# A change to a kernel

A Trainium2 kernel in raw Bass. Each change is traced through the code before it is run; then its result is given, and at the end why.

## The inputs

From the reference program:

~~~python
D_MODEL = 1024
BATCH = 1
SEQ = 512
DEPTH = 2
HEAD_DIM = 64
N_MEM = 256
MEM_HEADS = 4
CROSS_WIDTH = MEM_HEADS * HEAD_DIM
MIX_WIDTH = 12 * HEAD_DIM
ATTN_WIDTH = MIX_WIDTH + CROSS_WIDTH
EPS = 1e-6
NEG = -1e30
MLA_HEADS = 12
MLA_Q_RANK = 384
MLA_KV_RANK = 256
MLA_NOPE = 64
MLA_ROPE = 32
MLA_V = 64
MLA_QK = MLA_NOPE + MLA_ROPE
ROPE_THETA = 10000.0
Q_BLOCK = 128
MLA_IN = MLA_Q_RANK + MLA_KV_RANK + MLA_ROPE + CROSS_WIDTH
SWA_Q_HEADS = 12
SWA_KV_HEADS = 4
SWA_GROUP = SWA_Q_HEADS // SWA_KV_HEADS
WINDOW = 128
SWA_IN = (SWA_Q_HEADS + 2 * SWA_KV_HEADS) * HEAD_DIM + CROSS_WIDTH
D_FF = 4 * D_MODEL
N_MLA_LAYERS = (DEPTH + 1) // 2
N_SWA_LAYERS = DEPTH // 2
DEPTH_2 = 1
CONV_WIDTH_A = D_MODEL // 2
CONV_K = 3
N_HEADS = 8
N_KV_GROUPS = 2
HEADS_PER_GROUP = N_HEADS // N_KV_GROUPS
ATTN_WIDTH_2 = N_HEADS * HEAD_DIM
KV_WIDTH = N_KV_GROUPS * HEAD_DIM
CMP_BLOCK = 32
CMP_STRIDE = 16
SEL_BLOCK = 64
N_SEL = 16
WINDOW_2 = 512
N_NSA_BRANCH = 3
D_FF_2 = 2816
def setup_inputs(seed=0):
    out = dict(first_inputs(seed))
    for name, value in second_inputs(seed + 1).items():
        if name != "x":
            out[name + "_2"] = value
    return out
def setup_inputs(seed=0):
    import zlib
    import numpy as np
    out = dict(_drawn_inputs(seed))
    spreads = {}
    factors = {'attn_norm_g': 5.722,
     'mem_norm_g': 8.0,
     'mla_q_norm_g': 8.0,
     'mla_kv_norm_g': 8.0,
     'swa_sinks': 21.64,
     'norm1_g_2': 3.039,
     'q_norm_g_2': 31.841,
     'k_norm_g_2': 32.543,
     'cmp_k_pe_2': 23.021,
     'cmp_v_pe_2': 31.632,
     'norm2_g_2': 14.154,
     'ffn_conv_b_2': 20.921}
    for name, (base, spread) in spreads.items():
        noise = np.random.default_rng([zlib.crc32(name.encode()), seed]).standard_normal(out[name].shape)
        drawn = base * np.exp(spread * noise) if base else spread * noise
        out[name] = __import__('jax').numpy.asarray(drawn.astype(out[name].dtype))
    for name, factor in factors.items():
        out[name] = (out[name] * factor).astype(out[name].dtype)
    return out
~~~

## The kernel

This version passes the check below. Parts that the changes do not touch are left out, as marked.

~~~python
import math
from contextlib import ExitStack
import numpy as np
import concourse.bass as bass
from concourse import mybir
F32 = mybir.dt.float32
F32R = mybir.dt.float32r
I32 = mybir.dt.int32
ALU = mybir.AluOpType
ACT = mybir.ActivationFunctionType
AXX = mybir.AxisListType.X
P = 128
S = 512
NT = S // P
D = 1024
KD = D // P
NMEM = 256
EPS = 1e-6
MASKED = 1e30
HD = 64
NH = 12
# ... lines 22 to 25 left out
NROPE, FIRST_Q = NH * ROPE // P, 14
NKV = 4
NH2 = 8
NG = 2
CMP = 32
NCMP = (S - CMP) // (CMP // 2) + 1
CH = 8
NCH = 4
FF2 = 22
FF2P = 24
RING = 4
AHEAD = 3
TURN_LAG, VALUE_LAG = 5, 7
CHANNELS, LAST_V = 8, 23
NGATE = 3 * NH2
# ... lines 41 to 50 left out
    at, out = 0, {}
# ... lines 52 to 59 left out
GAIN, NGAIN = columns([
# ... lines 61 to 65 left out
        self.steps, self.tile0, self.out0 = {}, {}, {}
# ... lines 67 to 69 left out
        self.steps[name] = [(self.tiles + t, c, w, k, self.outs + o) for t, c, w, k, o in steps]
# ... lines 71 to 75 left out
        for i, (t, _, _, _, o) in enumerate(every):
# ... lines 77 to 83 left out
        at = 0
        for name, steps in self.steps.items():
# ... lines 86 to 130 left out
NORMS = [("in0", KD), ("mem", KD), ("c_kv", KKV), ("c_q", KQ), ("mlp0", KD), ("in1", KD), ("mlp1", KD),
         ("final", KD), ("norm1", KD), ("norm2", KD)]
NORM_NO = {name: i for i, (name, _) in enumerate(NORMS)}
# ... lines 134 to 136 left out
    if norm in ("final", "norm1"):
# ... lines 138 to 144 left out
    step = fn(1) - fn(0)
# ... lines 146 to 150 left out
    def step(self, ins):
        ins.then_inc(self.sem, 1)
        self.n += 1
    def wait(self):
        self.eng.wait_ge(self.sem, self.more + self.n)
    def then(self, ins):
        self.step(ins)
        self.wait()
# ... lines 159 to 170 left out
def program(nc, stream, gains, consts, x, mem, pos_rows, pos_cols, cmp_w1, cmp_w2, out):
    plan = PLAN
    ctx = ExitStack()
    with ctx:
        def tensor(stack, name, shape, dt=F32):
            row = 4 * math.prod(shape[1:])
            return stack.enter_context(nc.sbuf_tensor(name, shape, dt, align_bytes=32 if row % 2048 else 2048))
        X = tensor(ctx, "X", [P, KD, S])
# ... lines 179 to 183 left out
        ACC = tensor(ctx, "ACC", [P, S])
        SQ = tensor(ctx, "SQ", [P, S])
        TMP = tensor(ctx, "TMP", [P, 2, S])
# ... lines 187 to 190 left out
        GV = tensor(ctx, "GV", [P, NGAIN])
        GF = tensor(ctx, "GF", [P, KD])
        SM = tensor(ctx, "SM", [P, 54])
        POSI = tensor(ctx, "POSI", [P, 2, NT], I32)
        UNUSED = tensor(ctx, "UNUSED", [P, 1])
        VAR, STD, RCOL, POSQ = SM[:, 0:4], SM[:, 4:8], SM[:, 8:12], SM[:, 12:16]
        LEAST, SUM, RS = SM[:, 16:24], SM[:, 24:32], SM[:, 32:40]
        SINK, CB = SM[:, 40:52], SM[:, 52:54]
        RMEM, RKV, RQ = SM[:, 16:20], SM[:, 20:24], SM[:, 24:28]
        BANK = [ctx.enter_context(nc.psum_tensor(f"bank{i}", [P, S], F32)) for i in range(8)]
        with ExitStack() as block1:
# ... lines 202 to 232 left out
            with ExitStack() as swa:
# ... lines 234 to 236 left out
                V1 = tensor(swa, "V1", [P, NT, NKV * HD])
                DIST = tensor(swa, "DIST", [P, NT, 2 * P])
                BIAS = tensor(swa, "BIAS", [P, 2, NT, 2 * P + 1])
# ... lines 240 to 253 stand in the diff
                    KNL = tensor(q_k_v, "KNL", [P, 2, NG, S], F32R)
                    VN = tensor(q_k_v, "VN", [P, NT, 2 * P])
                    VC = tensor(q_k_v, "VC", [P, 4, P])
                    PROB2 = tensor(q_k_v, "PROB2", [P, 2, S])
                    PT2 = tensor(q_k_v, "PT2", [P, 2, S])
                    W2 = tensor(q_k_v, "W2", [P, HD])
                    H1 = tensor(q_k_v, "H1", [P, 64])
                    PEW = tensor(q_k_v, "PEW", [P, 2, HD])
                    UP = tensor(q_k_v, "UP", [P, S + 2])
                    KC = tensor(q_k_v, "KC", [HD, 64])
                    KCT = tensor(q_k_v, "KCT", [HD, 2, 64])
                    KB = tensor(q_k_v, "KB", [P, NG, 64])
                    HS = tensor(q_k_v, "HS", [P, NT, NH])
                    CS = tensor(q_k_v, "CS", [P, 3, 32])
                    GATE = tensor(q_k_v, "GATE", [P, NT, NGATE])
                    NRCOL = POSQ
                PROBW = W1[:].rearrange("p j x h -> p (j x h)").rearrange("p (a n) -> p a n", n=S)
                PC, PCT = KCS[:, 0, :, :], KCS[:, 1, :, :]
# ... lines 272 to 282 left out
        def signal(name):
            if name not in signals:
                signals[name] = ctx.enter_context(nc.semaphore(name))
            return signals[name]
        raw_in = [signal(f"raw_in{j}") for j in range(RING)]
        hi_done, lo_done = signal("hi_done"), signal("lo_done")
        products_done = signal("products_done")
        drained = signal("drained")
# ... lines 291 to 295 left out
        diag_done, scale_done = signal("diag_done"), signal("scale_done")
        scale_used = signal("scale_used")
        def const(name, a=0, n=1):
            return CT[:, CONST[name] + a:CONST[name] + a + n]
        def gain(name, j=0):
            if name == "final_norm1":
                return GF[:, j:j + 1]
            return GV[:, GAIN[name] + j:GAIN[name] + j + 1]
        IDENT, ONES, TRI = const("ident", 0, P), const("ones", 0, P), const("tri", 0, S)
        def blk(t, n=1):
            return slice(t * P, (t + n) * P)
# ... lines 307 to 361 left out
        TURNED = {name: [(o + 3) % RING, 4, 7] for name, o in AFTER.items()}
        for units, _, _ in ATTENTION.values():
            h = 0
# ... lines 365 to 382 stand in the diff
            return TMP[:, 1, :] if norm in ("in0", "mem") and m % 2 else SQ
        def squares_sum(norm):
            return TMP[:, 1, :] if norm == "norm1" else ACC
        block = ctx.enter_context(nc.Block())
        @block.sync
        def _(sp):
            def load(n, slot, source):
                if not (isinstance(n, int) and n < RING):
                    sp.wait_ge(lo_done, n - RING + 1)
# ... lines 392 to 449 left out
        def _(pe):
# ... lines 451 to 485 left out
            def sums(norm, tokens=S, bank=4):
                def step():
                    pe.wait_ge(added, squares_end(norm))
                    for t in range(tokens // P):
                        ins = pe.matmul(BANK[bank][:, t:t + 1], squares_sum(norm)[:, blk(t)], ONES[:, 0:1],
                                        start=True, stop=True)
                    ins.then_inc(sums_done, 1)
                return step
            def scales(norm, tokens=S, diagonal=ACC, bank=5):
                def step():
                    n = NORM_NO[norm]
                    if n:
                        pe.wait_ge(scale_used, n - (norm == "norm1"))
                    pe.wait_ge(diag_done, n + 1)
                    pe.matmul(BANK[bank][:, 0:tokens], ONES, diagonal[:, 0:tokens], start=True, stop=True
                              ).then_inc(scale_done, 1)
                return step
# ... lines 503 to 611 left out
            dense(lambda _: plan.steps["mem"], 0, operand(MH_, ML_), n_tok=NMEM,
                  token_major={2: 0, 3: 1, 6: 0, 7: 1},
                  ready=lambda o, k, i: (signal("mem_lo"), k + 1, k),
                  after={0: [scales("c_kv")], 1: [rotate_key], 3: [sums("c_q")], 5: [scales("c_q")]})
            def rotate_query(r):
                def step():
                    pe.wait_ge(drained, plan.out0["up0"] + FIRST_Q + r + 1)
                    if r >= 2:
                        pe.wait_ge(signal("q0_rotated_read"), r - 1)
                    else:
                        pe.wait_ge(signal("key_ready"), 1)
                    pe.matmul(BANK[6 + r % 2][:], const("rot_mla", 0, P), TMP[:, r % 2, :], start=True, stop=True
                              ).then_inc(signal("q0_rotated"), 1)
                return step
            dense(lambda _: plan.steps["up0"], 0,
# ... lines 627 to 629 left out
                  after={FIRST_Q + r + 1: [rotate_query(r)] for r in range(NROPE)})
# ... lines 631 to 634 left out
            dense(lambda _: plan.steps["in1"], 0, operand(XH, XL), token_major={2 + b: b for b in range(NT)},
                  ready=lambda o, k, i: (signal("in1_x_lo"), k + 1, k),
                  after={0: [sums("in1")], 1: [scales("in1")]})
            attention("swa", (drained, plan.out0["wo1"]), (signal("column_zeroed"), len(SCORES["swa"])),
                      (signal("split_lo"), SPLIT_AT["in2"] - 2))
            dense(lambda _: plan.steps["wo1"], 0, operand(XH, XL), ready=heads_ready("swa"),
                  released=signal("wo1_operand_read"))
# ... lines 642 to 658 stand in the diff
                    pe.wait_ge(signal("w_cmp_in"), 32)
                    for j in range(16):
                        pe.matmul(BANK[4][:, 0:4 * NCMP].rearrange("p (x g n) -> p x g n", x=2, g=NG),
                                  W1[:, j, :, :].rearrange("p x h -> p (x h)"), KCS[:, :, :, 2 * j:2 * j + 16 * (NCMP - 1) + 1:16],
                                  start=j == 0, stop=j == 15)
                    pe.wait_ge(signal("positions_weighted"), 2)
                    ins = pe.matmul(BANK[4][:, 128:129], PEW[:].rearrange("p x h -> p (x h)"), ONES[:, 0:1], start=True, stop=True)
                    ins.then_inc(signal("cmp_hidden"), 1)
                elif step == 2:
                    pe.wait_ge(signal("cmp_silu"), 2)
                    pe.matmul(BANK[4][0:HD, 256:256 + 2 * NCMP], W2[0:HD, :], H1[0:HD, 0:2 * NCMP], start=True, stop=True)
                    for g in range(NG):
                        ins = pe.matmul(BANK[4][0:NCMP, 320 + HD * g:320 + HD * (g + 1)],
                                        H1[HD:P, g * NCMP:(g + 1) * NCMP], W2[HD:P, :], start=True, stop=True)
                    ins.then_inc(signal("cmp_out"), 1)
                else:
# ... lines 675 to 682 stand in the diff
                for half in range(2):
                    for b in (2 * half, 2 * half + 1):
                        for pair in range(NH2 // 2):
                            at = b % 2 * 256 + pair * 64
# ... lines 687 to 689 left out
            def cmp_turn():
                pe.wait_ge(signal("cmp_weighted"), 2)
                for g, bank in ((0, BANK[7]), (1, BANK[6])):
                    for b in range(NT):
                        ins = pe.transpose(bank[:, blk(b)], PC[:, b // 2, (b % 2 * NG + g) * P:(b % 2 * NG + g + 1) * P],
# ... lines 695 to 705 stand in the diff
            attention("nsa", meanwhile={4: cmp_turn})
            pe.wait_ge(signal("ya_lo"), 4)
            def merge_operand(o, k):
# ... lines 709 to 719 left out
            dense(ffn_part, 0, operand(XH, XL), ready=lambda o, k, i: (signal("norm2_x_lo"), k + 1, k),
                  after={0: [sums("norm2")], 1: [scales("norm2")]})
# ... lines 722 to 726 left out
        def _(act):
# ... lines 728 to 736 left out
            def keep_ahead(o, tiles=AHEAD):
                while ahead[0] <= min(plan.out_tile[o] + tiles, plan.tiles - 1):
                    n = ahead[0]
                    hi_part(lambda c: n, 0)
                    ahead[0] += 1
# ... lines 742 to 746 left out
            def split_q(ready, src, dst):
                act.wait_ge(*ready)
                for half in range(2):
                    rows = slice(HD * half, HD * half + HD)
                    ins = act.activation(dst[rows, half, :], src[rows, :], ACT.Copy)
                ins.then_inc(signal("split_hi"), 1)
            def split_k(ready, src, dst):
                act.wait_ge(*ready)
                for half in range(2):
                    for to in range(2):
                        ins = act.activation(dst[HD * to:HD * to + HD, half, :], src[HD * half:HD * half + HD, :],
                                             ACT.Copy)
                ins.then_inc(signal("split_hi"), 1)
# ... lines 760 to 919 left out
            for o in range(6, FIRST_Q):
# ... lines 921 to 925 left out
                act.activation(V0[:, b, first:first + n], BANK[(up0 + o) % RING][:, 0:n], ACT.Copy,
                               scale=RKV[:, b:b + 1]).then_inc(drained, 1)
# ... lines 928 to 945 left out
            for o in range(14):
                keep_ahead(in1 + o)
                if 1 <= o < 3:
                    split_k((drained, in1 + o), PROB1[:, o - 1, :], K1H[:, 2 * (o - 1):2 * o, :])
                elif 7 <= o < 13:
                    split_q((drained, in1 + o), PROB1[:, (o - 5) % 4, :], Q1[:, 2 * (o - 7):2 * (o - 6), :])
# ... lines 952 to 1028 stand in the diff
                for g, bank in ((0, BANK[7]), (1, BANK[6])):
                    act.wait_ge(signal("cmp_turned"), g + 1)
                    act.activation(PCT[:, g, :], bank[:], ACT.Copy).then_inc(signal("cmp_copied"), 1)
            attention("nsa", {5: cmp_copy, 12: lambda: keep_ahead(mo)})
            for m in range(KD):
                for g in range(2):
                    keep_ahead(mo + 4 * m + g)
                    act.wait_ge(drained, mo + 4 * m + g + 1)
                    act.activation(TMP[:, g, :], TMP[:, g, :], ACT.Sigmoid).then_inc(signal("merge_gate"), 1)
# ... lines 1038 to 1063 left out
        def _(dve):
            own = Order(dve, signal("dve_own"))
            def add_square(norm, m, tokens=S):
                g, sq, total = square_no(norm, m), squares_of(norm, m), squares_sum(norm)
                dve.wait_ge(squared, g + 1)
                if m == 0:
                    ins = dve.tensor_copy(total[:, 0:tokens], sq[:, 0:tokens])
                else:
                    dve.wait_ge(added, g)
                    ins = dve.tensor_tensor(total[:, 0:tokens], total[:, 0:tokens], sq[:, 0:tokens], ALU.add)
                ins.then_inc(added, 1)
# ... lines 1075 to 1101 left out
            def x_lo(stage, norm_gain, m):
                dve.wait_ge(signal(stage + "_x_hi"), m + 1)
                dve.scalar_tensor_tensor(XL[:, m, :], X[:, m, :], gain(norm_gain, m), XH[:, m, :].bitcast(F32),
                                         ALU.mult, ALU.subtract).then_inc(signal(stage + "_x_lo"), 1)
# ... lines 1106 to 1191 left out
            def output_projection(stage, norm, x_stage, own_operand=False):
                o0 = plan.out0[stage]
                for m in range(KD + 1):
# ... lines 1195 to 1197 left out
                    if m < KD:
                        bank = output(o0 + m)
                        dve.tensor_tensor(X[:, m, :], X[:, m, :], bank[:], ALU.add).then_inc(drained, 1)
                    if m >= 1:
                        if own_operand or m == KD:
# ... lines 1203 to 1208 stand in the diff
                    static = isinstance(i, int)
                    for m in range(CH + 1):
                        if m < CH:
# ... lines 1212 to 1221 left out
                        if m >= 1:
                            dve.wait_ge(signal(name + "_h_hi"), over(lambda c: CH * c + m, i))
                            dve.tensor_tensor(HL[:, m - 1, :], AB[:, (m - 1) % 2, :], HH[:, m - 1, :].bitcast(F32),
                                              ALU.subtract).then_inc(signal(name + "_h_lo"), 1)
                    for m in range(KD + 1):
                        if m < KD:
# ... lines 1228 to 1230 left out
                                dve.wait_ge(signal(name + "_x_added"), over(lambda c: KD * c + m - 1, i))
                            dve.tensor_tensor(DT[:, m % 2, :], BANK[(o0 + 8 + m) % RING][:], RB2[:], ALU.mult
                                              ).then_inc(drained, 1)
# ... lines 1234 to 1248 stand in the diff
            in0, memo = plan.out0["in0"], plan.out0["mem"]
            dve.memset(ACC[:], 1.0).then_inc(signal("acc_set"), 1)
            dve.wait_ge(signal("first_gains_in"), 16)
# ... lines 1252 to 1394 left out
            dve.tensor_tensor(GF[:], GV[:, GAIN["final"]:GAIN["final"] + KD], GV[:, GAIN["norm1"]:GAIN["norm1"] + KD],
                              ALU.mult).then_inc(signal("gains_done"), 1)
            dve.wait_ge(signal("gains_done"), 1)
            mlp("mlp1", "final", "final_norm1", "in2")
            scale_columns("final", D, diagonal=TMP[:, 0, :])
            scale_columns("norm1", D, of_normed=True, bank=7)
# ... lines 1401 to 1414 stand in the diff
                dve.tensor_scalar(NRCOL, RCOL, -1.0, None, ALU.mult).then_inc(signal("scale_negated"), 1)
                own.then(dve.tensor_scalar(gain("q"), gain("q"), -SCALE, None, ALU.mult))
            in2 = plan.out0["in2"]
            def in2_out(o):
                if o == LAST_V:
                    for half in range(2):
                        for b in (2 * half, 2 * half + 1):
                            dve.tensor_scalar(VN[:, b, :], output(in2 + LAST_V - 3 + b)[:, 0:2 * P], RCOL[:, b:b + 1],
                                              None, ALU.mult).then_inc(drained, 1)
                        gates(half)
                        if half == 0:
                            cmp_weights(0)
                    return
                bank = output(in2 + o)
                if o in (6, 7):
                    for g in range(NG):
                        rows = slice(HD * g, HD * g + HD)
                        own.step(dve.tensor_tensor(KCS[0:HD, o - 6, g, :], bank[rows, :], RBC[rows, :], ALU.mult))
                        ins = dve.tensor_tensor(KCS[HD:P, o - 6, g, 0:S - 1], bank[rows, 1:S], RBC[rows, 1:S], ALU.mult)
                        if g == 0:
                            own.step(ins)
                    ins.then_inc(drained, 1)
                elif o < 6:
                    dve.tensor_tensor(R32[:, o, :], bank[:], RBC[:], ALU.mult).then_inc(drained, 1)
                else:
                    m, q = (o - CHANNELS) // 3, (o - CHANNELS) % 3
                    if m and q == 0:
                        dve.wait_ge(signal("ya_done"), m)
                    dve.tensor_tensor(PROB2[:, (0, 1, 1)[q], :], bank[:], RBC[:], ALU.mult).then_inc(drained, 1)
                    if q == 1:
                        dve.wait_ge(drained, in2 + o + 1)
                        own.then(dve.tensor_tensor(UP[:, 2:S + 2], PROB2[:, 0, :], PROB2[:, 1, :], ALU.mult))
                        convolve(PROB2[:, 0, :], UP, lambda t: gain("conv_a", 3 * m + t))
                    elif q == 2:
                        dve.wait_ge(drained, in2 + o + 1)
                        if m >= 2:
# ... lines 1451 to 1459 stand in the diff
                ins = dve.scalar_tensor_tensor(dst, src[:, 2:S + 2], tap(2), dst, ALU.mult, ALU.add)
                if done:
# ... lines 1462 to 1473 stand in the diff
                dve.wait_ge(signal("head_spread"), j + 1)
# ... lines 1475 to 1484 stand in the diff
                dve.tensor_tensor(SQ[:], TURN[:, j % 2, :], SIN2[:], ALU.mult).then_inc(signal("head_rotated_read"), 1)
                dve.wait_ge(signal("head_normed"), j + 1)
                own.then(dve.tensor_tensor(R32[:, j, :], TMP[:, j % 2, :], COS2[:], ALU.mult))
                dve.wait_ge(signal("head_rotated_read"), j + 1)
                dve.tensor_tensor(R32[:, j, :], R32[:, j, :], SQ[:], ALU.add).then_inc(signal("head_done"), 1)
            def head_split_lo(j):
# ... lines 1491 to 1494 left out
            def cmp_softmax(_):
# ... lines 1496 to 1507 left out
                for half in range(2):
                    p = PC[:, half, :].rearrange("p (b h n) -> p (b h) n", h=NH2, n=32)
                    least, total, weight = (CS[:, q, 16 * half:16 * half + 16] for q in range(3))
                    dve.wait_ge(signal("cmp_exp"), half + 1)
                    own.then(dve.tensor_reduce(total, p, AXX, ALU.add))
                    own.then(dve.reciprocal(weight, total))
            def cmp_weights(half):
                p = PC[:, half, :].rearrange("p (b h n) -> p (b h) n", h=NH2, n=32)
                weight = CS[:, 2, 16 * half:16 * half + 16]
                own.then(dve.tensor_tensor(weight.rearrange("p (b h) -> p b h", h=NH2),
                                           weight.rearrange("p (b h) -> p b h", h=NH2),
# ... lines 1519 to 1547 stand in the diff
                own.then(dve.tensor_scalar(g, g, 1.0, None, ALU.add))
                own.then(dve.reciprocal(g, g))
# ... lines 1550 to 1561 stand in the diff
            for m in range(KD):
                if m:
                    dve.wait_ge(signal("mix_lo"), m)
                for g in range(2):
                    dve.tensor_tensor(TMP[:, g, :], output(mo + 4 * m + g)[:], RBC[:], ALU.mult).then_inc(drained, 1)
                for g in range(2):
                    bank = output(mo + 4 * m + 2 + g)
# ... lines 1569 to 1575 left out
                dve.scalar_tensor_tensor(X[:, m, :], X[:, m, :], gain("final", m), FINAL[:], ALU.mult, ALU.mult
                                         ).then_inc(signal("x_normed"), 1)
# ... lines 1578 to 1625 left out
    n, _, width = blocks.shape
# ... lines 1627 to 1629 left out
        at = b % per_tile * width
# ... lines 1631 to 1661 left out
    a_b, a_c, a_x, q, kc, vc, ksl, vsl, kwn, vwn, g_nsa, g_merge = np.split(
        w, np.cumsum([512, 512, 512, 512] + [P] * 6 + [24]), axis=1)
# ... lines 1664 to 1674 left out
        for half in range(2):
# ... lines 1676 to 1710 left out
    rows = np.arange(P)
# ... lines 1712 to 1747 left out
~~~

## The check

Each version is built for the chip and then run in the instruction-level simulator with its race detector on. The run must end, and the outputs must be finite and agree with the reference within bounds. A version can fail by a data race, a semaphore race, a deadlock, NaN or inf, wrong values, a read of memory that it has not written, or a refusal by the build. The simulator fills memory that was never written with NaN and refuses most reads of bytes that still belong to an earlier tile.

## Change 1, to the kernel above

~~~diff
--- before.py
+++ after.py
@@ -240,14 +240,16 @@
                 POSB1 = tensor(swa, "POSB1", [P, S], I32)
                 POSF1 = POSB1[:].bitcast(F32)
         with ExitStack() as block2:
+            W1 = tensor(block2, "W1", [P, 16, 2, HD])
             YAH = tensor(block2, "YAH", [P, 4, S], F32R)
             YAL = tensor(block2, "YAL", [P, 4, S], F32R)
             with ExitStack() as before:
                 R32 = tensor(before, "R32", [P, 6, S])
                 KCS = tensor(before, "KCS", [P, 2, NG, S])
-                W1 = tensor(before, "W1", [P, 16, 2, HD])
                 FINAL = tensor(before, "FINAL", [P, S])
                 TURN = tensor(before, "TURN", [P, 2, S])
+                with ExitStack() as head_scales:
+                    WIDE = tensor(head_scales, "WIDE", [P, 2, S])
                 with ExitStack() as q_k_v:
                     QN = tensor(q_k_v, "QN", [P, NH2, S], F32R)
                     KNH = tensor(q_k_v, "KNH", [P, 2, NG, S], F32R)
@@ -365,18 +367,25 @@
             for u in units:
                 u.head = h
                 h += u.head_end is not None
-        AFTER_OUT = {4: [("sum", 0)], 5: [("sum", 1)], 6: [("sum", 2)], 7: [("sum", 3), ("scale", 0)],
-                     8: [("sum", 4), ("spread", 0), ("compress", 1)], 9: [("sum", 5), ("spread", 1), ("rotate", 0)],
-                     10: [("rotate", 1), ("compress", 2), ("scale", 1)], 11: [("spread", 2), ("compress", 3)],
-                     12: [("rotate", 2), ("spread", 3)], 13: [("rotate", 3), ("spread", 4)],
-                     14: [("rotate", 4), ("spread", 5)], 15: [("rotate", 5)], 17: [("cmp_scores", 0)]}
-        for j in range(6):
-            AFTER_OUT.setdefault(11 + j, []).append(("split", j))
-            AFTER_OUT.setdefault(12 + j, []).append(("split_lo", j))
-        IN2 = []
-        for o in list(range(CHANNELS + 12)) + [LAST_V]:
-            IN2.append(("out", o))
-            IN2 += AFTER_OUT.get(o, [])
+        PE_AFTER = {3: [("sum", 0)], 4: [("sum", 1), ("sum", 2)], 5: [("sum", 3)], 6: [("sum", 4), ("spread", 0)],
+                    7: [("sum", 5), ("spread", 1)], 8: [("spread", 2)], 9: [("compress", 1), ("spread", 3)],
+                    11: [("spread", 4)], 12: [("compress", 2), ("spread", 5)], 15: [("compress", 3)],
+                    18: [("cmp_scores", 0)]}
+        ACT_AFTER = {2: [("square", 0)], 3: [("square", 1), ("square", 2)], 4: [("square", 3), ("std", 0)],
+                     5: [("square", 4), ("widen", 0), ("widen", 1)], 6: [("square", 5), ("widen", 2)],
+                     7: [("rotate", 0), ("std", 1), ("widen", 3)], 8: [("rotate", 1)],
+                     9: [("rotate", 2), ("split", 0), ("widen", 4)], 10: [("ya", 0), ("rotate", 3), ("widen", 5)],
+                     11: [("cmp_silu", 0), ("split", 1)], 12: [("rotate", 4)], 13: [("ya", 1), ("split", 2)],
+                     14: [("rotate", 5)], 15: [("split", 3)], 16: [("ya", 2), ("split", 4), ("cmp_std", 0)],
+                     17: [("split", 5)], 19: [("ya", 3), ("cmp_exp", 0)]}
+        DVE_AFTER = {4: [("var", 0), ("scale", 0)], 6: [("norm", 0)], 7: [("norm", 1), ("var", 1)],
+                     8: [("scale", 1), ("rotated", 0), ("norm", 2)], 9: [("rotated", 1), ("norm", 3)],
+                     10: [("split_lo", 0), ("cmp_bias", 0)], 11: [("ya_lo", 0), ("rotated", 2), ("norm", 4)],
+                     13: [("cmp_rows", 0), ("rotated", 3), ("norm", 5)], 14: [("ya_lo", 1), ("rotated", 4), ("split_lo", 1)],
+                     15: [("split_lo", 2)], 16: [("rotated", 5), ("cmp_var", 0)],
+                     17: [("ya_lo", 2), ("cmp_keys", 0), ("split_lo", 3), ("split_lo", 4)],
+                     19: [("split_lo", 5), ("cmp_softmax", 0), ("ya_lo", 3)]}
+        IN2_OUTS = list(range(CHANNELS + 12)) + [LAST_V]
         def squares_of(norm, m):
             if norm == "norm1":
                 return TMP[:, 0, :]
@@ -642,17 +651,18 @@
             mlp("mlp1")
             def head_sum(j):
                 pe.wait_ge(signal("head_squares"), j + 1)
+                squares = (ACC, SQ)[j % 2]
                 for b in range(NT):
                     at = b * NH + 2 * j
-                    ins = pe.matmul(BANK[6 - j // 3][:, at:at + 2], ACC[:, blk(b)], const("head_rows", 0, 2), start=True,
+                    ins = pe.matmul(BANK[6 - j // 3][:, at:at + 2], squares[:, blk(b)], const("head_rows", 0, 2), start=True,
                                     stop=True)
                 ins.then_inc(signal("head_sums"), 1)
             def head_spread(j):
                 pe.wait_ge(signal("head_scales_wide"), j + 1)
-                if j:
-                    pe.wait_ge(signal("head_normed"), j)
+                if j >= 2:
+                    pe.wait_ge(signal("head_normed"), j - 1)
                 for b in range(NT):
-                    ins = pe.transpose(BANK[6][:, blk(b)], TURN[:, j % 2, blk(b)], IDENT)
+                    ins = pe.transpose(BANK[6 + j % 2][:, blk(b)], WIDE[:, j % 2, blk(b)], IDENT)
                 ins.then_inc(signal("head_spread"), 1)
             def compress(step):
                 if step == 1:
@@ -675,8 +685,8 @@
                     pe.wait_ge(signal("cmp_squares"), 1)
                     pe.matmul(BANK[4][0:HD, 128:128 + 2 * NCMP], ONES[0:HD, 0:HD], KCT[:, 1, 0:2 * NCMP],
                               start=True, stop=True).then_inc(signal("cmp_sums"), 1)
-            after = {0: [sums("final"), sums("norm1", bank=7)],
-                     1: [scales("final", diagonal=TMP[:, 0, :]), scales("norm1", bank=6)]}
+            after = {1: [sums("final"), sums("norm1", bank=7)],
+                     2: [scales("final", diagonal=TMP[:, 0, :]), scales("norm1", bank=6)]}
             def cmp_scores(_):
                 pe.wait_ge(signal("kc_done"), 1)
                 pe.wait_ge(signal("head_done"), 6)
@@ -695,11 +705,9 @@
                                            IDENT)
                     ins.then_inc(signal("cmp_turned"), 1)
             pe_steps = {"sum": head_sum, "spread": head_spread, "compress": compress, "cmp_scores": cmp_scores}
-            for what, j in IN2:
-                if what == "out":
-                    last = j
-                elif what in pe_steps:
-                    after.setdefault(last, []).append(lambda step=pe_steps[what], j=j: step(j))
+            for o, steps in PE_AFTER.items():
+                for what, j in steps:
+                    after.setdefault(o, []).append(lambda step=pe_steps[what], j=j: step(j))
             dense(lambda _: plan.steps["in2"], 0, operand(XH, XL),
                   token_major={LAST_V - 3 + b: b for b in range(NT)},
                   ready=lambda o, k, i: (signal("in2_x_lo"), k + 1, k), after=after)
@@ -952,77 +960,80 @@
             def memory_queries(j):
                 return lambda: split_q((drained, in1 + 13 + j), QX1[j], QX[:, 2 * j:2 * j + 2, :])
             attention("swa", {3: memory_queries(0), 6: memory_queries(1)})
+            act.dma_start(W1[:], cmp_w1).then_inc(signal("w_cmp_in"), 16)
+            act.dma_start(W2[:], cmp_w2).then_inc(signal("w_cmp_in"), 16)
             output_projection("wo1", "mlp1", "mlp1")
             act.wait_ge(signal("gains_done"), 1)
             act.dma_start(POSB2[:], pos_rows[1]).then_inc(signal("pos2_in"), 16)
             mlp("mlp1", "final", "final_norm1", "in2")
-            act.dma_start(W1[:], cmp_w1).then_inc(signal("w_cmp_in"), 16)
-            act.dma_start(W2[:], cmp_w2).then_inc(signal("w_cmp_in"), 16)
             in2 = plan.out0["in2"]
             keep_ahead(in2)
             std("final")
             std("norm1")
             def head_square(j):
                 act.wait_ge(drained, in2 + j + 1)
-                if j:
-                    act.wait_ge(signal("head_sums"), j)
+                if j >= 2:
+                    act.wait_ge(signal("head_sums"), j - 1)
+                elif j == 0:
+                    act.wait_ge(scale_done, NORM_NO["norm1"] + 1)
+                act.activation((ACC, SQ)[j % 2][:], R32[:, j, :], ACT.Square).then_inc(signal("head_squares"), 1)
+            def head_std(g):
+                act.wait_ge(signal("head_var"), g + 1)
+                act.activation(HS[:, :, 6 * g:6 * g + 6], HS[:, :, 6 * g:6 * g + 6], ACT.Sqrt
+                               ).then_inc(signal("head_std"), 1)
+            def head_widen(j):
+                act.wait_ge(signal("head_scales"), j // 3 + 1)
+                if j >= 2:
+                    act.wait_ge(signal("head_spread"), j - 1)
+                act.activation(WIDE[:, j % 2, :].rearrange("p (b h n) -> p b h n", b=NT, h=2),
+                               HS[:, :, 2 * j:2 * j + 2].unsqueeze(3).to_broadcast([P, NT, 2, HD]), ACT.Copy
+                               ).then_inc(signal("head_scales_wide"), 1)
+            def head_rotate(j):
+                act.wait_ge(signal("head_normed"), j + 1)
+                if j >= 2:
+                    act.wait_ge(signal("head_rotated_read"), j - 1)
+                for head in range(2):
+                    low, high = (slice(HD * head + HD // 2 * q, HD * head + HD // 2 * (q + 1)) for q in range(2))
+                    act.activation(TURN[low, j % 2, :], TMP[high, j % 2, :], ACT.Copy, scale=-1.0)
+                    ins = act.activation(TURN[high, j % 2, :], TMP[low, j % 2, :], ACT.Copy)
+                ins.then_inc(signal("head_rotated"), 1)
+            def head_split(j):
+                if j < 2:
+                    split_k((signal("head_done"), j + 1), R32[:, j, :], KNH[:, j, :, :])
                 else:
-                    act.wait_ge(scale_done, NORM_NO["norm1"] + 1)
-                act.activation(ACC[:], R32[:, j, :], ACT.Square).then_inc(signal("head_squares"), 1)
-            for what, j in IN2:
-                if what == "out" and j == LAST_V:
-                    act.wait_ge(signal("scale_negated"), 1)
-                    for b in range(NT):
-                        o = in2 + LAST_V - NT + 1 + b
-                        keep_ahead(o, 1)
-                        act.wait_ge(drained, o + 1)
-                        act.activation(GATE[:, b, :], BANK[o % RING][:, 2 * P:2 * P + NGATE], ACT.Exp,
-                                       scale=NRCOL[:, b:b + 1]).then_inc(signal("gate_exp"), 1)
-                elif what == "out":
-                    keep_ahead(in2 + j)
-                    if CHANNELS <= j < LAST_V and (j - CHANNELS) % 3 == 2:
-                        m = (j - CHANNELS) // 3
-                        act.wait_ge(signal("ya_done"), m + 1)
-                        act.activation(YAH[:, m, :], PT2[:, m % 2, :], ACT.Copy).then_inc(signal("ya_hi"), 1)
-                elif what == "sum":
-                    head_square(j)
-                elif what == "scale":
-                    act.wait_ge(signal("head_var"), j + 1)
-                    act.activation(HS[:, :, 6 * j:6 * j + 6], HS[:, :, 6 * j:6 * j + 6], ACT.Sqrt
-                                   ).then_inc(signal("head_std"), 1)
-                elif what == "spread":
-                    act.wait_ge(signal("head_scales"), j // 3 + 1)
-                    if j >= 2:
-                        act.wait_ge(signal("head_rotated_read"), j - 1)
-                    act.activation(TURN[:, j % 2, :].rearrange("p (b h n) -> p b h n", b=NT, h=2),
-                                   HS[:, :, 2 * j:2 * j + 2].unsqueeze(3).to_broadcast([P, NT, 2, HD]), ACT.Copy
-                                   ).then_inc(signal("head_scales_wide"), 1)
-                elif what == "rotate":
-                    act.wait_ge(signal("head_normed"), j + 1)
-                    for head in range(2):
-                        low, high = (slice(HD * head + HD // 2 * q, HD * head + HD // 2 * (q + 1)) for q in range(2))
-                        act.activation(TURN[low, j % 2, :], TMP[high, j % 2, :], ACT.Copy, scale=-1.0)
-                        ins = act.activation(TURN[high, j % 2, :], TMP[low, j % 2, :], ACT.Copy)
-                    ins.then_inc(signal("head_rotated"), 1)
-                elif what == "compress" and j == 1:
-                    act.wait_ge(signal("cmp_bias"), 1)
-                    for x_ in range(2):
-                        rows = slice(HD * x_, HD * x_ + HD)
-                        act.activation(H1[rows, 0:2 * NCMP], BANK[4][rows, 2 * NCMP * x_:2 * NCMP * (x_ + 1)], ACT.Silu,
-                                       bias=CB[rows, 0:1]).then_inc(signal("cmp_silu"), 1)
-                elif what == "split":
-                    if j < 2:
-                        split_k((signal("head_done"), j + 1), R32[:, j, :], KNH[:, j, :, :])
-                    else:
-                        split_q((signal("head_done"), j + 1), R32[:, j, :], QN[:, 2 * (j - 2):2 * (j - 1), :])
-                elif what == "cmp_scores":
-                    for half in range(2):
-                        act.wait_ge(signal("cmp_shifted"), half + 1)
-                        act.activation(PC[:, half, :], PC[:, half, :], ACT.Exp, scale=-1.0
-                                       ).then_inc(signal("cmp_exp"), 1)
-                elif what == "compress" and j == 3:
-                    act.wait_ge(signal("cmp_var"), 1)
-                    act.activation(KC[:, 0:2 * NCMP], KC[:, 0:2 * NCMP], ACT.Sqrt).then_inc(signal("cmp_std"), 1)
+                    if j == 2:
+                        act.wait_ge(signal("head_spread"), 6)
+                    split_q((signal("head_done"), j + 1), R32[:, j, :], QN[:, 2 * (j - 2):2 * (j - 1), :])
+            def ya_hi(m):
+                act.wait_ge(signal("ya_done"), m + 1)
+                act.activation(YAH[:, m, :], PT2[:, m % 2, :], ACT.Copy).then_inc(signal("ya_hi"), 1)
+            def cmp_silu(_):
+                act.wait_ge(signal("cmp_bias"), 1)
+                for x_ in range(2):
+                    rows = slice(HD * x_, HD * x_ + HD)
+                    act.activation(H1[rows, 0:2 * NCMP], BANK[4][rows, 2 * NCMP * x_:2 * NCMP * (x_ + 1)], ACT.Silu,
+                                   bias=CB[rows, 0:1]).then_inc(signal("cmp_silu"), 1)
+            def cmp_std(_):
+                act.wait_ge(signal("cmp_var"), 1)
+                act.activation(KC[:, 0:2 * NCMP], KC[:, 0:2 * NCMP], ACT.Sqrt).then_inc(signal("cmp_std"), 1)
+            def cmp_exp(_):
+                for half in range(2):
+                    act.wait_ge(signal("cmp_shifted"), half + 1)
+                    act.activation(PC[:, half, :], PC[:, half, :], ACT.Exp, scale=-1.0).then_inc(signal("cmp_exp"), 1)
+            act_steps = {"square": head_square, "std": head_std, "widen": head_widen, "rotate": head_rotate,
+                         "split": head_split, "ya": ya_hi, "cmp_silu": cmp_silu, "cmp_std": cmp_std, "cmp_exp": cmp_exp}
+            for o in IN2_OUTS:
+                if o < LAST_V:
+                    keep_ahead(in2 + o)
+                    for what, j in ACT_AFTER.get(o, []):
+                        act_steps[what](j)
+            act.wait_ge(signal("scale_negated"), 1)
+            for b in range(NT):
+                o = in2 + LAST_V - NT + 1 + b
+                keep_ahead(o, 1)
+                act.wait_ge(drained, o + 1)
+                act.activation(GATE[:, b, :], BANK[o % RING][:, 2 * P:2 * P + NGATE], ACT.Exp,
+                               scale=NRCOL[:, b:b + 1]).then_inc(signal("gate_exp"), 1)
             act.wait_ge(signal("ya_lo"), 4)
             mo = plan.out0["merge"]
             def cmp_copy():
@@ -1203,6 +1214,15 @@
                             dve.wait_ge(drained, o0 + m)
                             x_lo(x_stage, norm, m - 1)
                         add_square(norm, m - 1)
+            def weigh_positions():
+                dve.wait_ge(signal("w_cmp_in"), 32)
+                for x_, name in enumerate(("pe_k", "pe_v")):
+                    weighted = R32[:, 0:2, :].rearrange("p a (j h) -> p (a j) h", h=HD)
+                    embedding = GV[:, GAIN[name]:GAIN[name] + 16].unsqueeze(2).to_broadcast([P, 16, HD])
+                    own.then(dve.tensor_tensor(weighted, W1[:, :, x_, :], embedding, ALU.mult))
+                    dve.tensor_reduce(PEW[:, x_, :], weighted.rearrange("p j h -> p h j"), AXX, ALU.add
+                                      ).then_inc(signal("positions_weighted"), 1)
+                    dve.wait_ge(signal("positions_weighted"), x_ + 1)
             def mlp(name, norm_after, gain_after, stage_after):
                 o0 = plan.out0[name]
                 def chunk(i):
@@ -1234,15 +1254,20 @@
                             dve.wait_ge(drained, over(lambda c: out_of(c) + 1, i))
                             dve.tensor_tensor(X[:, m, :], X[:, m, :], DT[:, m % 2, :], ALU.add
                                               ).then_inc(signal(name + "_x_added"), 1)
-                        if static and i == NCH - 1 and m >= 1:
-                            x_lo(stage_after, gain_after, m - 1)
-                            add_square(norm_after, m - 1)
-                            if norm_after == "final":
-                                add_square("norm1", m - 1)
+                        if static and i == NCH - 1:
+                            if 1 <= m < KD:
+                                x_lo(stage_after, gain_after, m - 1)
+                            if m == KD - 1:
+                                x_lo(stage_after, gain_after, m)
+                            if m >= 1:
+                                add_square(norm_after, m - 1)
+                                if norm_after == "final":
+                                    add_square("norm1", m - 1)
                 chunk(0)
                 with dve.Fori(1, NCH - 1) as i:
                     chunk(i)
                 if norm_after == "final":
+                    weigh_positions()
                     dve.wait_ge(signal("pos2_in"), 16)
                     angles(POSB2[:], POSF2[:], const("inv_nsa"), ANG2[:, 0, :], ANG2[:, 1, :], COS2[:], SIN2[:], "angles2")
                 chunk(NCH - 1)
@@ -1401,14 +1426,6 @@
             scale_rows("final", FINAL)
             scale_rows("norm1", RBC, bank=6)
             def prepare_compression():
-                dve.wait_ge(signal("w_cmp_in"), 32)
-                for x_, name in enumerate(("pe_k", "pe_v")):
-                    weighted = PROB2[:].rearrange("p a (j h) -> p (a j) h", h=HD)
-                    embedding = GV[:, GAIN[name]:GAIN[name] + 16].unsqueeze(2).to_broadcast([P, 16, HD])
-                    own.then(dve.tensor_tensor(weighted, W1[:, :, x_, :], embedding, ALU.mult))
-                    dve.tensor_reduce(PEW[:, x_, :], weighted.rearrange("p j h -> p h j"), AXX, ALU.add
-                                      ).then_inc(signal("positions_weighted"), 1)
-                    dve.wait_ge(signal("positions_weighted"), x_ + 1)
                 own.step(dve.memset(UP[:, 0:2], 0.0))
                 own.step(dve.memset(VC[:], 0.0))
                 own.step(dve.memset(KB[:], 0.0))
@@ -1451,9 +1468,10 @@
                             dve.wait_ge(signal("ya_lo"), m - 1)
                         dve.tensor_tensor(PT2[:, m % 2, :], PROB2[:, 0, :], PROB2[:, 1, :], ALU.mult
                                           ).then_inc(signal("ya_done"), 1)
-                        dve.wait_ge(signal("ya_hi"), m + 1)
-                        dve.tensor_tensor(YAL[:, m, :], PT2[:, m % 2, :], YAH[:, m, :].bitcast(F32), ALU.subtract
-                                          ).then_inc(signal("ya_lo"), 1)
+            def ya_lo(m):
+                dve.wait_ge(signal("ya_hi"), m + 1)
+                dve.tensor_tensor(YAL[:, m, :], PT2[:, m % 2, :], YAH[:, m, :].bitcast(F32), ALU.subtract
+                                  ).then_inc(signal("ya_lo"), 1)
             def convolve(dst, src, tap, done=None):
                 own.then(dve.tensor_scalar(dst, src[:, 0:S], tap(0), None, ALU.mult))
                 own.then(dve.scalar_tensor_tensor(dst, src[:, 1:S + 1], tap(1), dst, ALU.mult, ALU.add))
@@ -1462,12 +1480,14 @@
                     ins.then_inc(done, 1)
                 else:
                     own.then(ins)
-            def head_scale(g):
+            def head_var(g):
                 dve.wait_ge(signal("head_sums"), 3 * g + 3)
                 heads = slice(6 * g, 6 * g + 6)
                 dve.tensor_scalar(HS[:, :, heads],
                                   BANK[6 - g][:, 0:NT * NH].rearrange("p (b h) -> p b h", h=NH)[:, :, heads], 1.0 / HD, EPS,
                                   ALU.mult, ALU.add).then_inc(signal("head_var"), 1)
+            def head_scale(g):
+                heads = slice(6 * g, 6 * g + 6)
                 dve.wait_ge(signal("head_std"), g + 1)
                 dve.reciprocal(HS[:, :, heads], HS[:, :, heads]).then_inc(signal("head_scales"), 1)
             def head_norm(j):
@@ -1475,10 +1495,11 @@
                 if j >= 2:
                     dve.wait_ge(signal("head_done"), j - 1)
                 dve.scalar_tensor_tensor(TMP[:, j % 2, :], R32[:, j, :], gain(("k_sel", "k_win", "q")[min(j, 2)]),
-                                         BANK[6][:], ALU.mult, ALU.mult).then_inc(signal("head_normed"), 1)
+                                         BANK[6 + j % 2][:], ALU.mult, ALU.mult).then_inc(signal("head_normed"), 1)
             def head_rotated(j):
                 if j == 0:
                     dve.wait_ge(signal("sines2"), 2)
+                    dve.wait_ge(signal("head_sums"), 6)
                 else:
                     dve.wait_ge(signal("head_done"), j)
                 dve.wait_ge(signal("head_rotated"), j + 1)
@@ -1519,29 +1540,29 @@
                                            GATE[:, 2 * half:2 * half + 2, 0:NGATE:3], ALU.mult))
                 dve.tensor_tensor(p, p, weight.unsqueeze(2).to_broadcast([P, 16, 32]), ALU.mult
                                   ).then_inc(signal("cmp_weighted"), 1)
-            def compress(step):
-                w = 2 * NCMP
-                if step == 1:
-                    dve.wait_ge(signal("cmp_hidden"), 1)
-                    dve.tensor_copy(CB[:, 0:1], BANK[4][:, 128:129]).then_inc(signal("cmp_bias"), 1)
-                elif step == 2:
-                    dve.wait_ge(signal("cmp_out"), 1)
-                    for q in range(4):
-                        own.step(dve.tensor_copy(VC[32 * q:32 * q + NCMP, q, :], BANK[4][0:NCMP, 320:448]))
-                    own.then(dve.tensor_copy(KCT[:, 0, 0:w], BANK[4][0:HD, 256:256 + w]))
-                    dve.tensor_tensor(KCT[:, 1, 0:w], KCT[:, 0, 0:w], KCT[:, 0, 0:w], ALU.mult
-                                      ).then_inc(signal("cmp_squares"), 1)
-                else:
-                    dve.wait_ge(signal("cmp_sums"), 1)
-                    dve.tensor_scalar(KC[:, 0:w], BANK[4][0:HD, 128:128 + w], 1.0 / HD, EPS, ALU.mult, ALU.add
-                                      ).then_inc(signal("cmp_var"), 1)
-                    dve.wait_ge(signal("cmp_std"), 1)
-                    own.then(dve.reciprocal(KC[:, 0:w], KC[:, 0:w]))
-                    own.then(dve.scalar_tensor_tensor(KC[:, 0:w], KCT[:, 0, 0:w], gain("k_cmp")[0:HD, :], KC[:, 0:w],
-                                                      ALU.mult, ALU.mult))
-                    kc = KC[:, 0:w].rearrange("p (g n) -> p g n", g=NG)
-                    own.step(dve.tensor_copy(KB[0:HD, :, 0:NCMP], kc))
-                    dve.tensor_copy(KB[HD:P, :, 32:32 + NCMP], kc).then_inc(signal("kc_done"), 1)
+            w = 2 * NCMP
+            def cmp_bias(_):
+                dve.wait_ge(signal("cmp_hidden"), 1)
+                dve.tensor_copy(CB[:, 0:1], BANK[4][:, 128:129]).then_inc(signal("cmp_bias"), 1)
+            def cmp_rows(_):
+                dve.wait_ge(signal("cmp_out"), 1)
+                for q in range(4):
+                    own.step(dve.tensor_copy(VC[32 * q:32 * q + NCMP, q, :], BANK[4][0:NCMP, 320:448]))
+                own.then(dve.tensor_copy(KCT[:, 0, 0:w], BANK[4][0:HD, 256:256 + w]))
+                dve.tensor_tensor(KCT[:, 1, 0:w], KCT[:, 0, 0:w], KCT[:, 0, 0:w], ALU.mult
+                                  ).then_inc(signal("cmp_squares"), 1)
+            def cmp_var(_):
+                dve.wait_ge(signal("cmp_sums"), 1)
+                dve.tensor_scalar(KC[:, 0:w], BANK[4][0:HD, 128:128 + w], 1.0 / HD, EPS, ALU.mult, ALU.add
+                                  ).then_inc(signal("cmp_var"), 1)
+            def cmp_keys(_):
+                dve.wait_ge(signal("cmp_std"), 1)
+                own.then(dve.reciprocal(KC[:, 0:w], KC[:, 0:w]))
+                own.then(dve.scalar_tensor_tensor(KC[:, 0:w], KCT[:, 0, 0:w], gain("k_cmp")[0:HD, :], KC[:, 0:w],
+                                                  ALU.mult, ALU.mult))
+                kc = KC[:, 0:w].rearrange("p (g n) -> p g n", g=NG)
+                own.step(dve.tensor_copy(KB[0:HD, :, 0:NCMP], kc))
+                dve.tensor_copy(KB[HD:P, :, 32:32 + NCMP], kc).then_inc(signal("kc_done"), 1)
             def gates(half):
                 dve.wait_ge(signal("gate_exp"), 2 * half + 2)
                 g = GATE[:, 2 * half:2 * half + 2, :]
@@ -1550,12 +1571,15 @@
                 if half == 0:
                     own.then(dve.tensor_scalar(GATE[:, 0, 0:NGATE:3], GATE[:, 0, 0:NGATE:3], const("cmp_valid"), None,
                                                ALU.mult))
-            for what, j in IN2:
-                if what not in ("sum", "split"):
-                    {"out": in2_out, "scale": head_scale, "spread": head_norm, "rotate": head_rotated,
-                     "compress": compress, "split_lo": head_split_lo, "cmp_scores": cmp_softmax}[what](j)
-                if what == "out" and j == 3:
+            dve_steps = {"var": head_var, "scale": head_scale, "norm": head_norm, "rotated": head_rotated,
+                         "split_lo": head_split_lo, "ya_lo": ya_lo, "cmp_bias": cmp_bias, "cmp_rows": cmp_rows,
+                         "cmp_var": cmp_var, "cmp_keys": cmp_keys, "cmp_softmax": cmp_softmax}
+            for o in IN2_OUTS:
+                in2_out(o)
+                if o == 3:
                     prepare_compression()
+                for what, j in DVE_AFTER.get(o, []):
+                    dve_steps[what](j)
             dve.wait_ge(signal("ya_done"), 4)
             attention("nsa", {2: lambda: cmp_weights(1)})
             mo = plan.out0["merge"]
~~~

### Trace

**Step 1. The hunks.**
- Tensors: `W1` moves to the head of `block2`. `WIDE` [P,2,S] is opened and closed before `q_k_v`.
- Schedule: `PE_AFTER`, `ACT_AFTER` and `DVE_AFTER` replace `IN2`.
- PE: squares alternate `ACC`/`SQ`, spreads alternate banks 6/7 and read `WIDE`, and the final/norm1 sums and scales move one output later.
- ACT: `W1`/`W2` DMAs move before `output_projection("wo1")`, and steps become functions with their own waits.
- DVE: `weigh_positions` moves into `mlp` with scratch `R32`. `x_lo` of the last m is earlier. `ya_lo`, `head_var` and the `cmp_*` steps are separated, and `head_rotated(0)` gains a wait.

**Step 2. Layout.** `block2` was YAH+YAL 16384, R32 12288, KCS 8192, W1 8192, FINAL 2048, TURN 4096, so `q_k_v` began at 51200. With W1 first the sum is still 51200. WIDE takes 51200..55296 and is released, so QN starts there too and WIDE lies on `QN[:, 0:2, :]`. No peak grows, since WIDE is smaller than QN.

**Step 3. Does a QN write hit a live WIDE?** `head_split(2)` writes `QN[:, 0:2]`. It first runs `act.wait_ge(signal("head_spread"), 6)`, reached when all six transposes have read WIDE. `head_split(3)` starts at QN slot 2. Closed.

**Step 4. WIDE and TURN reuse.** `widen(2)` waits `head_spread` ≥ 1, `widen(5)` waits ≥ 4: slot j%2 was last read by spread j-2. `rotate(2)` waits `head_rotated_read` ≥ 1, `rotate(5)` ≥ 4, so TURN is safe.

**Step 5. ACC and SQ.** `square(0)` waits for norm1's `scale_done`, after PE has read the ACC diagonal. DVE's earlier reads of SQ precede that diagonal. `square(2)` waits sums ≥ 1, `square(5)` sums ≥ 4. DVE overwrites SQ in `rotated(0)`, behind the new `head_sums` ≥ 6. PE's last SQ read is sum 5, so this holds.

**Step 6. PSUM.** Sums 0..2 use bank 6, 3..5 bank 5. `spread(0)` needs widen 0, hence scale 0, hence var 0's read of bank 6. Bank 7 held norm1's sums, read before output 0. Spread 2 into bank 6 waits `head_normed` ≥ 1; spread 5 into bank 7 waits ≥ 4. DVE norm j and PE spread j+1 use different banks, which satisfies the Trainium skill's PSUM rule that engines be guarded by bank. In bank 4, compress 2 waits for both SiLU reads and compress 3 for `cmp_squares`.

**Step 7. Can the three lists deadlock?**
- First trips: square 2 needs sum 0 (PE after 3). Sums 1 and 2 follow output 4, then var 0, std 0, scale 0 complete, and ACT after 5 widens 0 and 1.
- Middle: ACT after 7 does rotate 0 (norm 0, DVE 6), std 1 (var 1, DVE 7, needing sum 5 and spread 1 on PE 7), then widen 3, needing scale 1 on DVE 8. That requires output 8, whose tiles must fit AHEAD = 3. The tile map is left out; one or two tiles per output fit.
- ACT 10 needs `ya_done` from output 10. ACT 12 needs norm 4 (DVE 11) and thus spread 4 (PE 11). ACT 13 needs spread 5 (PE 12).
- Last: rotate 5 (ACT 14) needs norm 5 (DVE 13); rotated 5, `cmp_var` and `cmp_std` meet at 16; keys at 17 precede scores at PE 18. At 19 ACT performs ya 3 before `cmp_exp`, while DVE's softmax feeds `cmp_shifted`. No cycle appears in the printed waits.

**Step 8. TMP, PT2 and split_lo.** Norm j waits `head_done` ≥ j-1, after TMP's readers for j-2. For m=2 and m=3, PT2 writes wait `ya_lo` ≥ 1 and ≥ 2, supplied at 11 and 14. Every `split_lo` j follows ACT's split j: 0 at 10 after 9, 5 at 19 after 17.

**Step 9. Does compress 1 see all of KCS?** Its printed body waits only `w_cmp_in` and `positions_weighted`, now both early. KCS x=1 is written by `in2_out(7)`. The old order had spread 0 immediately before compress 1, proving DVE was past output 7. Now spread 2 waits `head_normed` ≥ 1, from norm 0 after output 6. By RING, output 9 needs only output 5 drained. Those waits alone do not order it.

**Step 10. Another route for Step 9.** Output 9 also needs ACT's hi tiles. ACT after 7 stops in std 1 on `head_var` ≥ 2, and `var(1)` follows `in2_out(7)` on DVE. If an output takes two tiles, `keep_ahead(in2 + 7)` reaches at most the first tile of output 9. The rest waits for `keep_ahead(in2 + 8)`, behind std 1, and KCS is ordered. With one tile per output that route disappears. Four raw, hi and lo slots of 4 KiB would be 48 KiB beside roughly 101 KiB of `block2`, 48 KiB of X/XH/XL and the rest, which favours the smaller tile. The tile width is left out, so this remains the main risk.

**Step 11. Early W1/W2 DMA.** The DMA has no printed wait before it. Its 8192 bytes overlay the head of `block1`; `wo1` itself reads XH/XL. The `block1` sizes and last `swa` readers are left out. No printed access touches those bytes afterwards.

**Step 12. weigh_positions.** DVE waits `w_cmp_in` ≥ 32, both full DMA counts. `own.then` orders the product before the reduction, and `positions_weighted` orders the reduction before the next overwrite. PEW is written before PE's wait of 2. R32 is later rewritten by the same DVE after that wait. Whether POSB2 or ANG2 alias it is left out.

**Step 13. x_lo.** At m=7 DVE runs x_lo 6, x_lo 7, then `add_square(6)`. `x_lo(7)` waits `_x_hi` ≥ 8. A cycle would require ACT to square m=7 before its hi copy. The old x_lo-then-add order suits hi first, but the ACT lines are left out. Each m still gets exactly one x_lo.

**Step 14. Weighing.** The riskiest access is compress 1's read of `KCS[:, 1]`; `act.wait_ge(signal("head_var"), g + 1)` ahead of the next `keep_ahead` closes it if tiles are narrow. The early W1 DMA comes second. Head-pipeline reuse is covered by explicit waits. The forecast leans to a pass, with a data race as the alternative.

Verdict before the run: it passes the check (chance of passing: 59 in 100).

### Result

The version failed with a data race.

~~~text
RaceCondition: Single-core race (core 0)
READ(KCS) without proper synchronization with prior op WRITE(KCS) which is DVE instruction #1185, but this READ is only synchronized with DVE instructions through #1184.
Prior Instruction I-14158 : DVE TensorTensor wait:S[products_done]>=210 out=[dt.float32@KCS_set+1024:[[2048, 64], [1, 512]]] in=[dt.float32@bank0_set:[[512, 64], [1, 512]], dt.float32@RBC_set:[[512, 64], [1, 512]]] op=AluOpType.mult  update:S[dve_own]++1
Current Instruction I-6248 :  PE Matmult wait:S[w_cmp_in]>=32 out=[dt.float32@bank4_set:[[512, 128], [1, 124]]] in=[dt.float32@KCS_set:[[2048, 128], [512, 4], [16, 31]], dt.float32@W1_set:[[2048, 128], [1, 128]]] start_tensor_calc=True stop_tensor_calc=False tile_size=(128, 128) tile_position=(0, 0) 
~~~

## Trying a fix

Step 9. DVE #1185 writes `KCS[0:HD, 1, 0]` from bank 0 in `in2_out(7)`; the PE Matmult is compress 1, covered only through #1184, `norm 0`. `PE_AFTER` set it off. PE needs output 7's `drained` count: the read's own dependency, independent of tile width.

~~~diff
--- before.py
+++ after.py
@@ -667,4 +667,5 @@
             def compress(step):
                 if step == 1:
+                    pe.wait_ge(drained, plan.out0["in2"] + 8)
                     pe.wait_ge(signal("w_cmp_in"), 32)
                     for j in range(16):
~~~

Output 7 increments `drained` on its last `KCS` write, so a count of in2 + 8 puts all eight writes of outputs 6 and 7 before the compress 1 matmuls. DVE reaches that count with products PE issued before output 9, so no cycle appears. No space or increment changes. The remaining risk is a later fault hidden so far, likely in the left-out lines of `cmp_scores` or `head_split_lo`, whose order the new schedule also moved. Chance of passing: 80 in 100.

The patched version passed the check.

The pass bears out the missing wait. The patch cures the fault, since the wait covers the last `KCS` write of output 7 and asks for no later output. It gives up only the chance for compress 1 to start before that drain; the split schedules stay. The hidden fault feared in the left-out lines of `cmp_scores` or `head_split_lo` did not show. The patched version was not run on a chip.

## Why change 1 failed

The deciding rule comes from the overview page of the Trainium skill: engines run independently unless a semaphore orders them. Before the change, spread 0 ran ahead of compress 1 and waited, through the widening on ACT, for scale 0, which DVE ran after output 7.

On a chip PE could therefore read old or half-written `KCS[:, 1]` and corrupt the compressed values; how often is not run.

The trace in hindsight. Step 9 found the exact pair and concluded "Those waits alone do not order it". Step 10 then weighed against it a supposed route through `head_var` and `keep_ahead`, which by its own words exists only with two tiles per output. The run shows that no such route protected the read, and a delay resting on a guessed tile width could not outweigh the explicit waits. Step 14 should have forecast the data race.

The old protection came from `7: [("sum", 3), ("scale", 0)]`, and `DVE_AFTER` moves `("scale", 0)` to output 4. The fix attempt's sentence "`PE_AFTER` set it off" therefore names the wrong list: `PE_AFTER` moves compress 1 one output later and keeps spread 0 before it, but scale 0 no longer puts DVE past output 7. The slot size of 4 KiB behind Step 10's 48 KiB has no printed basis.

Step 11's early weight DMA, held only as a risk, remains in the patched version, which passed. The sums in Step 2 recount correctly.

To carry over. When a shared schedule is split into one list per engine, check every access to a buffer that engines share, moved or not: a semaphore wait, or a chain of them, must still order it against the other engines' conflicting accesses. A step that moves on one engine can break a chain that ended in an access on another. Do not let a prefetch delay based on an unseen tile size stand in for that order.
